# A change to a kernel

A Trainium2 kernel in raw Bass. Each change is traced through the code before it is run; then its result is given, and at the end why.

## The inputs

From the reference program:

~~~python
D_MODEL = 1024
BATCH = 1
SEQ = 512
DEPTH = 2
CHUNK = 64
RMS_EPS = 1e-6
DN_WIDTH = D_MODEL // 2
DN_DHEAD = 128
DN_HEADS = DN_WIDTH // DN_DHEAD
DN_CONV = 4
SA_WIDTH = D_MODEL // 4
SA_DHEAD = 64
SA_HEADS = SA_WIDTH // SA_DHEAD
SA_DKV = SA_DHEAD
IDX_HEADS = 4
IDX_DHEAD = 64
IDX_TOPK_MAX = 256
Q_BLOCK = 128
HG_WIDTH = D_MODEL // 4
HG_DHEAD = 64
HG_HEADS = HG_WIDTH // HG_DHEAD
D_MIX = DN_WIDTH + SA_WIDTH + HG_WIDTH
D_FF = 2816
FFN_CONV = 3
SPLIT_SIZES = (DN_WIDTH, DN_WIDTH, DN_WIDTH, DN_WIDTH, DN_HEADS, DN_HEADS,
               SA_WIDTH, SA_DKV, SA_DKV, IDX_HEADS * IDX_DHEAD, IDX_DHEAD, IDX_HEADS,
               HG_WIDTH, HG_WIDTH, HG_WIDTH, HG_WIDTH)
D_IN = sum(SPLIT_SIZES)
SPLIT_POINTS = tuple(int(p) for p in np.cumsum(SPLIT_SIZES)[:-1])
HEAD_DIM = 64
LRU_WIDTH = D_MODEL // 2
LRU_BLOCKS = LRU_WIDTH // HEAD_DIM
SB_HEADS = D_MODEL // 256
FOX_HEADS = D_MODEL // 256
SB_WIDTH = SB_HEADS * HEAD_DIM
CONV_WIDTH = 4
LRU_C = 8.0
def setup_inputs(seed=0):
    out = dict(first_inputs(seed))
    for name, value in second_inputs(seed + 1).items():
        if name != "x":
            out[name + "_2"] = value
    return out
def setup_inputs(seed=0):
    import zlib
    import numpy as np
    out = dict(_drawn_inputs(seed))
    spreads = {}
    factors = {'hg_lb': 7.337,
     'hg_norm': 2.996,
     'b_fgate_2': 34.216,
     'conv_b_2': 2.889,
     'b_rgate_2': 57.214,
     'b_igate_2': 32.888,
     'g_qk_2': 3.513}
    for name, (base, spread) in spreads.items():
        noise = np.random.default_rng([zlib.crc32(name.encode()), seed]).standard_normal(out[name].shape)
        drawn = base * np.exp(spread * noise) if base else spread * noise
        out[name] = __import__('jax').numpy.asarray(drawn.astype(out[name].dtype))
    for name, factor in factors.items():
        out[name] = (out[name] * factor).astype(out[name].dtype)
    return out
~~~

## The kernel

This version passes the check below. Parts that the changes do not touch are left out, as marked.

~~~python
from contextlib import ExitStack, contextmanager
import concourse.bass as bass
from concourse import mybir
F32 = mybir.dt.float32
F32R = mybir.dt.float32r
I32 = mybir.dt.int32
ALU = mybir.AluOpType
ACT = mybir.ActivationFunctionType
AX = mybir.AxisListType.X
P = 128
T = 512
NT = T // P
D = 1024
KD = D // P
# ... lines 15 to 42 left out
ADA = 9 * D
ADA_W = 384
NA = ADA // ADA_W // 2
AJ = ADA_W // P
# ... lines 47 to 74 left out
B_TAP, B_DNC, B_DNN, B_HGN, B_LB = 0, 2 * NF, 2 * NF + 48, 2 * NF + 49, 2 * NF + 50
A2_G, A2_ADA = 0, 24
B2_CW, B2_CB, B2_BR, B2_BI, B2_LAM, B2_GM, B2_QK, B2_C = 0, 16, 20, 24, 28, 32, 40, 42
class Event:
    def __init__(self, nc, ctx, name):
        self.sem = ctx.enter_context(nc.semaphore(name))
        self.name = name
        self.seen = {}
    def restart(self, key):
        self.seen[key] = [0, 0]
    def next(self, eng, n=1):
        at = self.seen.setdefault(id(eng), [0, 0])
        at[1] += n
        eng.wait_ge(self.sem, at[0] + at[1])
    def ring(self, eng, depth):
        at = self.seen.setdefault(id(eng), [0, 0])
# ... lines 91 to 101 left out
def loop(eng, times, per):
    base = {}
    for e in per:
        at = e.seen.setdefault(id(eng), [0, 0])
        base[e] = at[0] + at[1]
    with eng.Fori(0, times) as i:
        for e, n in per.items():
            e.seen[id(eng)] = [i * n + base[e], 0]
        yield i
        for e, n in per.items():
            assert e.seen[id(eng)][1] == n, (e.name, e.seen[id(eng)][1], n)
    for e, n in per.items():
        e.seen[id(eng)] = [base[e] + times * n, 0]
def program(nc, a, out):
    ctx = ExitStack()
    with ctx:
        def sb(name, *shape, dt=F32):
            return ctx.enter_context(nc.sbuf_tensor(name, list(shape), dt))
        def ev(name):
            return Event(nc, ctx, name)
        ps = ctx.enter_context(nc.psum_tensor("ps", [P, 8, 512], F32))
        xT = sb("xT", P, KD, T)
        at_h = (nc.sbuf_base + 31) // 32 * 32
        hT = sb("hT", P, KD, T)
# ... lines 126 to 136 stand in the diff
        negtri = sb("negtri", P, P)
        negones = sb("negones", P, P)
        strict = sb("strict", P, P)
        causaladd = sb("causaladd", P, T)
        chunkadd = sb("chunkadd", P, P)
        reset = sb("reset", P, T)
        hsel = sb("hsel", P, 4, P)
        epsc = sb("epsc", P, 1)
# ... lines 145 to 150 stand in the diff
        tiny = sb("tiny", 4, 2, 8)
        head = sb("head", 4, 8)
        lbs = sb("lbs", P, 2, 2)
        lb = sb("lb", P, 3, 2)
# ... lines 155 to 161 left out
        at_a = (nc.sbuf_base + 31) // 32 * 32
        arena = sb("arena", P, AN)
        def rounded(name, at_, *shape):
            return nc.alloc_sbuf_tensor_at(name, [P, *shape], F32R, offset=at_a + 4 * at_)
# ... lines 166 to 290 left out
        PAST = (5, 6)
# ... lines 292 to 301 left out
        s_raw = ev("s_raw")
        s_turn = ev("s_turn")
        h_sum = ev("h_sum")
        h_hi = ev("h_hi")
        small_hi = ev("small_hi")
# ... lines 307 to 312 stand in the diff
        const_ready = ev("const_ready")
        rows_clear = ev("rows_clear")
        xt_done = ev("xt_done")
        xt_copied = ev("xt_copied")
        pt_done = ev("pt_done")
# ... lines 318 to 324 left out
        dve_order = ev("dve_order")
        act_order = ev("act_order")
        pool_order = ev("pool_order")
# ... lines 328 to 333 left out
        sq_used = ev("sq_used")
        std_done = ev("std_done")
        rec_done = ev("rec_done")
# ... lines 337 to 464 left out
        def _(sp):
# ... lines 466 to 468 left out
            def slot(halves, i=None):
# ... lines 470 to 475 left out
                for dst, src in halves(p):
                    sp.dma_start(dst, src).then_inc(w_loaded[p].sem, 16)
# ... lines 478 to 483 left out
            def ffn(up, down):
                with sp.Fori(0, NF // 2) as i:
                    for j in range(2):
                        slot(lambda p: [(wring[:, p, h, :, :],
                                         up[:, :, bass.ds(i * (2 * P) + (j * P + h * F), P)])
# ... lines 489 to 501 left out
            def at_layer(src, l):
                return src[bass.ds(l, 1)].rearrange("l p k f -> (l p) k f")
# ... lines 504 to 508 left out
            def rows(dst, src, part):
                sp.dma_start(dst, src).then_inc(p_loaded[part].sem, 16)
            def rows_1a(l, part):
                A = prow[:, 0, l, 0, :]
                fc = a["ffn_conv"][l].rearrange("t (j p) -> (t j) p", p=P)
                rows(A[A_TAP:A_G, :], fc[0:4 * NF, :], part)
                for n, key in enumerate(("g_mix_pre", "g_mix_post", "g_ffn_pre", "g_ffn_post")):
                    rows(A[A_G + 8 * n:A_G + 8 * n + 8, :], a[key][l].rearrange("(k p) -> k p", p=P), part)
            def rows_1b(l, part):
                B = prow[:, 0, l, 1, :]
                fc = a["ffn_conv"][l].rearrange("t (j p) -> (t j) p", p=P)
                rows(B[B_TAP:B_DNC, :], fc[4 * NF:6 * NF, :], part)
                rows(B[B_DNC:B_DNN, :], a["dn_conv"][l].rearrange("t (j p) -> (t j) p", p=P), part)
                rows(B[B_DNN:B_DNN + 1, :], a["dn_norm"][l:l + 1, :], part)
                for h in range(2):
                    rows(B[B_HGN:B_HGN + 1, 64 * h:64 * h + 64], a["hg_norm"][l:l + 1, :], part)
                rows(B[B_LB:B_LB + 4, :], a["hg_lb"].rearrange("l (j p) -> (l j) p", p=P), part)
                rows(tiny[:, l, 0:1], a["dn_a_log"][l].rearrange("(h o) -> h o", o=1), part)
                rows(tiny[:, l, 1:2], a["dn_dt_bias"][l].rearrange("(h o) -> h o", o=1), part)
                rows(tiny[:, l, 2:3], a["b_fgate_2"][l].rearrange("(h o) -> h o", o=1), part)
            def rows_2(l, part):
                A, B = prow[:, 1, l, 0, :], prow[:, 1, l, 1, :]
                rows(A[A2_G:A2_G + 24, :], a["g_norm_2"][l].rearrange("j (k p) -> (j k) p", p=P), part)
                rows(A[A2_ADA:A2_ADA + 72, :], a["b_ada_2"][l].rearrange("(k p) -> k p", p=P), part)
                rows(B[B2_CW:B2_CW + 16, :], a["conv_w_2"][l].rearrange("t (j p) -> (t j) p", p=P), part)
                for at_, key in ((B2_CB, "conv_b_2"), (B2_BR, "b_rgate_2"), (B2_BI, "b_igate_2"),
                                 (B2_LAM, "lru_lambda_2"), (B2_GM, "g_mix_out_2")):
                    n = 8 if at_ == B2_GM else 4
                    rows(B[at_:at_ + n, :], a[key][l].rearrange("(k p) -> k p", p=P), part)
                for h in range(2):
                    rows(B[B2_QK:B2_QK + 2, 64 * h:64 * h + 64], a["g_qk_2"][l], part)
                rows(B[B2_C:B2_C + 8, :], a["c_2"].rearrange("b (k p) -> (b k) p", p=P), part)
            rows_1a(0, 0)
            for l in range(DEPTH):
# ... lines 543 to 563 left out
                ffn(at_layer(up1, l), dn1[bass.ds(l, 1)].rearrange("l f d -> (l f) d"))
            for l in range(DEPTH):
                begin(l * (SLOTS_2 // 2) + DEPTH * SLOTS_1 // 2)
                up = [up2[bass.ds(l, 1), j].rearrange("l p k f -> (l p) k f") for j in range(2)]
                dn = [dn2[bass.ds(l, 1), j].rearrange("l f d -> (l f) d") for j in range(2)]
# ... lines 569 to 584 left out
        def _(g):
            for ap, v in ((prow[:], 0.0), (ident[:], 0.0), (ones[:], 1.0), (bdones[:], 0.0), (level[:], 0.0),
                          (negtri[:], -1.0), (negones[:], -1.0), (strict[:], 1.0), (causaladd[:], 0.0),
                          (chunkadd[:], 0.0), (reset[:], 1.0), (hsel[:], 0.0), (epsc[:], EPS), (stair[:], 0.0), (rstd[:], 1.0)):
                g.memset(ap, v).then_inc(rows_clear.sem, 1)
            rows_clear.next(g, 15)
            def select(v, op, fill, base, ch, pat):
                g.affine_select(out=v, in_=v, compare_op=op, fill=fill, base=base,
                                pattern=pat, channel_multiplier=ch).then_inc(pool_order.sem, 1)
                pool_order.next(g)
            def put(ap, v):
                g.memset(ap, v).then_inc(pool_order.sem, 1)
                pool_order.next(g)
            select(ident[:], ALU.not_equal, 1.0, 0, 1, [[-1, P]])
            g.sem_inc(const_ready.sem, 1)
            put(stair[:, 31:32], 1.0)
            for h in range(2):
                put(bdones[64 * h:64 * h + 64, 64 * h:64 * h + 64], 1.0)
            g.tensor_copy(chunkmin[:], bdones[:]).then_inc(pool_order.sem, 1)
            pool_order.next(g)
            select(chunkmin[:], ALU.is_ge, 0.0, 0, -1, [[1, P]])
            g.tensor_scalar(chunkmin[:], chunkmin[:], -1.0, -NEG, ALU.add, ALU.mult).then_inc(pool_order.sem, 1)
            pool_order.next(g)
            for i, L in enumerate(LEVELS):
# ... lines 609 to 627 left out
            def conditioning(src, col):
                for n in range(NA * KD):
                    i, m = n_ada[0], n % KD
                    n_ada[0] += 1
                    if i >= 2:
                        g.wait_ge(ada_step.sem, i - 1)
                    at_ = n // KD * ADA_W
                    g.dma_start(wada[:, i % 2, :], src[:, m, bass.ds(col + at_, ADA_W)])\
                        .then_inc(ada_loaded[i % 2].sem, 16)
            def low_parts(o, lo, ks):
                for n, k in enumerate(ks):
                    g.wait_ge(o_hi.sem, n + 1)
                    g.tensor_tensor(lo[:, k, :], o[:, k, :], hh[:, k, :].bitcast(F32), ALU.subtract)\
                        .then_inc(o_lo.sem, 1)
            for l in range(DEPTH):
                for n in range(POOL_SPLITS):
                    p, h = (11 + n // 2) % 2, n % 2
                    if n == POOL_SPLITS - 2:
# ... lines 646 to 650 left out
                        for m in range(BY_POOL, HG_ITEMS):
                            L = LEVELS[m // 2]
                            x = hb[m % 2].rearrange("p (n c) -> p n c", c=2 * L)
                            g.wait_ge(hg_qk.sem, 2 * (m - 1))
                            g.tensor_tensor(he[m % 2].rearrange("p (n c) -> p n c", c=2 * L), x,
                                            x[:, :, L - 1:L].broadcast_to([P, T // (2 * L), 2 * L]), ALU.subtract)\
                                .then_inc(hg_sub.sem, 1)
                    g.wait_ge(w_hi.sem, l * TILES_1 + 21 + n)
                    g.tensor_tensor(wl[:, h, :, :], wring[:, p, h, :, :], wh[:, h, :, :].bitcast(F32), ALU.subtract)\
# ... lines 660 to 665 left out
            for l in range(DEPTH):
                g.dma_start(wsm[:, :, :], w2[bass.ds(l, 1)].rearrange("l p k f -> (l p) k f")[:, :, FXF:FXF + 4])\
# ... lines 668 to 670 left out
                for n, key in enumerate(("w_rgate_2", "w_igate_2")):
                    for o in range(2):
                        g.wait_ge(h_ready.sem, DEPTH * 2 * KD + l * 3 * KD + 2 * KD)
                        src = a[key][bass.ds(l, 1)].rearrange("l (j e) i o -> e i (l j) o", e=2)[o]
# ... lines 675 to 692 left out
                for n in range(2):
                    g.wait_ge(w_hi.sem, DEPTH * TILES_1 + l * TILES_2 + 3 * NF + 21 + n)
                    g.tensor_tensor(wl[:, n, :, :], wring[:, 0, n, :, :], wh[:, n, :, :].bitcast(F32), ALU.subtract)\
# ... lines 696 to 702 left out
        def _(s):
            link = Order(s, act_order)
            n_sq = [0]
            n_norm = [0]
            place = [0, 0, 0]
            n_split = [0]
            mm_done.seen[id(s)] = [0, 1]
            def begin(turns):
                for x in in_mixers:
                    x.restart(id(s))
# ... lines 713 to 726 left out
            def raw(dst, b, tiles_behind):
                at_ = mm_done.seen[id(s)]
                s.wait_ge(mm_done.sem, at_[0] + at_[1] - tiles_behind)
                s.activation(dst, ps[:, b, :], ACT.Copy).then_inc(v_raw.sem, 1)
                s.drain().then_inc(mm_free.sem, 1)
            def parts(shift=None):
                for k in range(KD):
# ... lines 734 to 736 left out
                    else:
                        s.activation(hh[:, k, :], sq[:, k % 4, :], ACT.Identity, bias=shift(k))\
# ... lines 739 to 744 left out
                if layer:
                    s.wait_ge(mixers_clear.sem, layer)
            def square(src):
                if n_sq[0] >= 4:
# ... lines 749 to 766 stand in the diff
                if k >= 4:
                    s.wait_ge(sq_used.sem, n_sq[0] + k - 3)
                s.activation(sq[:, sum_slot(k), :], src, ACT.Square).then_inc(sq_ready.sem, 1)
                if k == KD - 1:
                    n_sq[0] += KD
            def wide_norm(srcs, before=None, summed=False):
                for k, src in enumerate(srcs):
                    if before:
                        before(k)
                    if summed:
                        sum_square(k, src)
                    else:
                        square(src)
                s.wait_ge(sq_used.sem, n_sq[0])
                s.activation(std[0:NT, 0:P], ps[0:NT, 7, 0:P], ACT.Sqrt, bias=epsc[0:NT, 0:1], scale=1.0 / D)\
                    .then_inc(nr_std.sem, 1)
            def row_root(b, N, cols, n):
                s.wait_ge(sq_used.sem, n_sq[0])
                link(s.activation(std[0:N, 0:cols], ps[0:N, b, 0:cols], ACT.Ln, bias=epsc[0:N, 0:1], scale=1.0 / n))
                s.activation(rstd[0:N, 0:cols], std[0:N, 0:cols], ACT.Exp, scale=-0.5).then_inc(nr_done.sem, 1)
            def softmax(lgb, prb, mxb, smb, pTb, beside=None):
                def exp(i):
# ... lines 789 to 792 left out
                    s.activation(prb[:, i % 4, 0:K], lgb[:, i % 4, 0:K], ACT.Exp, scale=-1.0,
                                 bias=mxb[:, i % 4:i % 4 + 1], accum_out=smb[:, i % 4, 0:1])\
# ... lines 795 to 809 left out
            def up_weight(i, j, h):
                at_ = P + B_TAP + h * NF + j
                return par[:, :, :].rearrange("p a b -> p (a b)")[:, bass.ds(i * 2 + at_, 1)]
            def ffn(func, conv_first, after=None):
                s.preload_act_table(func)
                def tap(i, j, h):
                    if conv_first:
                        act_ready.ring(s, 2) if h == 0 else None
                        s.activation(conv[:, h, j, :], ps[:, 2 * j + h, :], ACT.Copy, scale=up_weight(i, j, h))\
# ... lines 819 to 831 left out
                per = {mm_done: 4, act_ready: 2}
                if conv_first:
                    per[act_in] = 2
                pairs(0, None)
                with loop(s, NF // 2 - 2, per) as i:
# ... lines 837 to 845 left out
            def gates_softplus(dst, tmp, bias):
                link(s.activation(tmp[0:4, :], dst[0:4, :], ACT.Abs))
                link(s.activation(tmp[0:4, :], tmp[0:4, :], ACT.Exp, scale=-1.0))
            s.preload_act_table_set("sqrt_and_others")
            s.wait_ge(rows_clear.sem, 15)
            for n in range(NT):
                if n % 2 == 0:
                    s.wait_ge(x_loaded[n // 2].sem, 16)
                link(s.activation(hT[:, 2 * n:2 * n + 2, :].rearrange("p a b -> p (a b)"), xs[:, n, :], ACT.Square,
                                  accum_out=std[:, n:n + 1]))
            s.activation(std[:, NT:2 * NT], std[:, 0:NT], ACT.Sqrt, bias=epsc[:, 0:1], scale=1.0 / D)\
                .then_inc(nr_std.sem, 1)
            for l in range(DEPTH):
# ... lines 859 to 881 left out
                def tap(j):
                    if j >= 2:
                        s.wait_ge(silu_done.sem, j - 1)
                    s.activation(cbuf[:, j % 2, :], ps[:, j % 4, :], ACT.Copy,
                                 scale=par[:, 1, B_DNC + 36 + j:B_DNC + 37 + j]).then_inc(conv_tap.sem, 1)
# ... lines 887 to 917 left out
                s.wait_ge(sq_used.sem, n_sq[0])
                s.activation(std[0:32, 0:P], ps[0:32, 7, 0:P], ACT.Sqrt, bias=epsc[0:32, 0:1])\
                    .then_inc(std_done.sem, 1)
# ... lines 921 to 929 left out
                s.activation(gtmp[0:4, :], gtmp[0:4, :], ACT.Ln, bias=1.0).then_inc(g_soft.sem, 1)
# ... lines 931 to 937 left out
                for q in range(2):
                    s.activation(hk[q], hk_in[q], ACT.Copy, scale=lb[:, 1, q:q + 1]).then_inc(act_order.sem, 1)
# ... lines 940 to 942 left out
                def decay(m):
# ... lines 944 to 947 left out
                    s.activation(he[m % 2], he[m % 2], ACT.Exp, scale=-1.0).then_inc(hg_exp.sem, 1)
                def parted(m):
# ... lines 950 to 957 left out
                    dst = qm[m % 2].rearrange("p (n h c) -> p n h c", h=2, c=c)
                    for h in range(2):
                        s.activation(dst[:, :, h, :], src.rearrange("p (n c) -> p n c", c=c), ACT.Copy,
                                     scale=bdones[:, 64 * h:64 * h + 1]).then_inc(hg_ke.sem, 1)
# ... lines 962 to 970 left out
                def uw(h, *keys):
                    for key in keys:
                        s.wait_ge(dn_p.sem, dn_count(*key))
                        src = ps[:, dn_bank(*key), :]
                        if key[0] == "U":
                            dst = dnT[:, 8 + key[1], :]
                        else:
                            dst = dnT[:, 4 + 2 * key[1]:6 + 2 * key[1], :]\
                                .rearrange("p h (n e c) -> p h n e c", n=NT, e=2)[:, :, :, key[2], :]
                            src = src.rearrange("p (h n c) -> p h n c", h=2, n=NT)
                        s.activation(dst, src, ACT.Copy).then_inc(dn_a.sem, 1)
# ... lines 982 to 1014 left out
                def deviation(N, cols, n):
                    s.wait_ge(sq_used.sem, n_sq[0])
                    s.wait_ge(rec_done.sem, n_norm[0])
                    n_norm[0] += 1
                    s.activation(std[0:N, 0:cols], ps[0:N, 7, 0:cols], ACT.Sqrt, bias=epsc[0:N, 0:1], scale=1.0 / n)\
                        .then_inc(std_done.sem, 1)
# ... lines 1021 to 1053 left out
            for l in range(DEPTH):
# ... lines 1055 to 1064 left out
                def down_square(d):
                    if d == 1:
                        link(s.activation(hgw[:, 0:4], par[:, 1, B2_LAM:B2_LAM + 4], ACT.Abs))
                        s.activation(hgw[:, 4:8], hgw[:, 0:4], ACT.Exp, scale=-1.0).then_inc(g_abs.sem, 1)
# ... lines 1069 to 1079 left out
                def gate(j):
# ... lines 1081 to 1087 left out
                    s.activation(lr_t[j], lr_t[j], ACT.Tanh, scale=hgw[:, 12 + j:13 + j]).then_inc(lr_tanh.sem, 1)
                for n in range(3, 21):
# ... lines 1090 to 1092 left out
                    if n == 4:
# ... lines 1094 to 1096 left out
                        s.activation(ftmp[0:4, :], ftmp[0:4, :], ACT.Ln, bias=1.0).then_inc(ff_ln.sem, 1)
# ... lines 1098 to 1104 left out
                    if n == 17:
                        for j in range(4):
                            lr_rec.next(s)
                            s.activation(lr_t[j], lr_t[j], ACT.Sqrt).then_inc(lr_root.sem, 1)
# ... lines 1109 to 1184 left out
        def _(pe):
# ... lines 1186 to 1188 left out
            n_sq = [0]
            n_norm = [0]
# ... lines 1191 to 1265 left out
            def norm_part(k, n, lhsT=None):
                sq_ready.next(pe)
                if k == 0 and n_norm[0]:
                    pe.wait_ge(std_done.sem, n_norm[0])
                pe.matmul(ps[:, 7, :], ones[:, 0:P] if lhsT is None else lhsT, sq[:, n_sq[0] % 4, :],
                          start=k == 0, stop=k == n - 1).then_inc(sq_used.sem, 1)
                n_sq[0] += 1
                if k == n - 1:
                    n_norm[0] += 1
            def norm(n, lhsT=None):
                for k in range(n):
                    norm_part(k, n, lhsT)
            def row_norms(n):
                for m in range(n):
                    stair_part(m, n)
                n_norm[0] += 1
            def stair_part(m, n):
                R = NT * n
                sq_ready.next(pe)
                if m == 0 and n_norm[0]:
                    pe.wait_ge(std_done.sem, n_norm[0])
                for t in range(NT):
                    j = NT * m + t
                    i = pe.matmul(ps[0:R, 7, 0:P], stair[:, 31 - j:31 - j + R],
                                  sq[:, n_sq[0] % 4, t * P:(t + 1) * P], start=j == 0, stop=j == R - 1)
                i.then_inc(sq_used.sem, 1)
                n_sq[0] += 1
            def row_casts(first, last):
                pe.wait_ge(rec_done.sem, n_norm[0])
                for m in range(first, last):
                    bc_used.ring(pe, 3)
                    for t in range(NT):
                        j = NT * m + t
                        i = pe.matmul(ps[:, 1 + m % 3, t * P:(t + 1) * P], ident[:, j:j + 1].broadcast_to([P, P]),
                                      rstd[:, 0:P], start=True, stop=True)
# ... lines 1301 to 1337 left out
            def row_part(b, k, n):
                sq_ready.next(pe)
                if k == 0 and n_norm[0]:
                    pe.wait_ge(std_done.sem, n_norm[0])
                for t in range(NT):
                    m = pe.matmul(ps[0:NT, b, 0:P], stair[:, 31 - t:31 - t + NT],
                                  sq[:, n_sq[0] % 4, t * P:(t + 1) * P],
                                  start=k == 0 and t == 0, stop=k == n - 1 and t == NT - 1)
                m.then_inc(sq_used.sem, 1)
                n_sq[0] += 1
            def total_parts(b):
                pe.wait_ge(sq_used.sem, n_sq[0] + KD - 2)
                if n_norm[0]:
                    pe.wait_ge(std_done.sem, n_norm[0])
                for j, slot in enumerate((0, sum_slot(KD - 1))):
# ... lines 1353 to 1357 left out
                    m.then_inc(sq_used.sem, 1)
                n_sq[0] += KD
# ... lines 1360 to 1367 left out
                row_cast(6)
            def row_cast(b):
                nr_done.next(pe)
                for t in range(NT):
                    m = pe.matmul(ps[:, b, t * P:(t + 1) * P], ident[:, t:t + 1].broadcast_to([P, P]),
# ... lines 1373 to 1382 stand in the diff
                    for k in ks:
                        m = pe.transpose(ps[:, 4 + n, k % 4 * P:(k % 4 + 1) * P], xT[:, k, n * P:(n + 1) * P], ident[:])
                    if ks[-1] % 4 == 3:
                        m.then_inc(out_tr.sem, 1)
            def ffn(ada=False, squares=True, last=False):
                first_tiles()
                for j in range(2):
# ... lines 1390 to 1396 stand in the diff
                        if ada and j == 1:
                            conditioned(i)
                place[1] += NF
                for n in range(NF):
                    w = parts_ready()
# ... lines 1402 to 1422 left out
                    if ada and n == 1:
                        conditioned(NA - 2)
                    if ada and n == 12:
                        conditioned(NA - 1)
# ... lines 1427 to 1447 left out
            for n in range(NT):
                m = pe.matmul(ps[:, 6, n * P:(n + 1) * P], rstd[:, n:n + 1].broadcast_to([P, P]), ident[:],
# ... lines 1450 to 1453 left out
            for l in range(DEPTH):
# ... lines 1455 to 1499 left out
                n_norm[0] += 1
# ... lines 1501 to 1504 left out
                pe.wait_ge(mm_free.sem, mm_free.seen[id(pe)][0] + mm_free.seen[id(pe)][1] + 2)
                def beside(i):
                    m = i // 2
                    if i % 2 and m < 8:
                        if m == 0:
                            pe.wait_ge(v_copied.sem, 1)
                            pe.wait_ge(rec_done.sem, n_norm[0])
# ... lines 1512 to 1712 left out
                pe.wait_ge(rec_done.sem, n_norm[0])
# ... lines 1714 to 1719 left out
                def sums(q):
# ... lines 1721 to 1725 left out
                    i.then_inc(sq_used.sem, 1)
# ... lines 1727 to 1744 left out
                pe.wait_ge(rec_done.sem, n_norm[0])
# ... lines 1746 to 1755 left out
            for l in range(DEPTH):
# ... lines 1757 to 1762 left out
                def column_sums(m):
                    sq_ready.next(pe)
                    if m == 0:
                        pe.wait_ge(std_done.sem, n_norm[0])
# ... lines 1767 to 1770 left out
                    i.then_inc(sq_used.sem, 1)
# ... lines 1772 to 1817 left out
                def scores(h):
                    q = h // 2
                    if h == 0:
                        at = mm_free.seen[id(pe)]
# ... lines 1822 to 1825 left out
                    for b in range(NT):
                        N = T - b * P
                        pe.matmul(ps[:, b, 0:N], sbk[:, h, b * P:(b + 1) * P], sbq[:, q, b * P:T],
                                  start=True, stop=True).then_inc(sb_z.sem, 1)
                def past(m):
                    h, b = m // NT, m % NT
                    N, q, at = T - b * P, h // 2, PAST[m % 2]
# ... lines 1833 to 1838 left out
                    pe.matmul(ps[:, at, 0:N], sbk[:, h, b * P:(b + 1) * P], sbq[:, q, b * P:T], start=True, stop=False)
                    for j in range(b, NT):
                        i = pe.matmul(ps[:, at, (j - b) * P:N], negtri[:] if j == b else negones[:],
                                      Ls[h % 2][:, j, 0:T - j * P], start=False, stop=j == NT - 1)
                    i.then_inc(sb_p.sem, 1)
                def breaks(m):
                    h, b = m // NT, m % NT
                    N, r = T - b * P, 64 * (h % 2)
# ... lines 1847 to 1851 left out
                    pe.matmul(ps[r:r + 64, 7, b * P:T], vtok[:, b, h * 64:h * 64 + 64], wsb[:, b, 0:N],
# ... lines 1853 to 1895 left out
        def _(v):
            link = Order(v, dve_order)
            mm_done.seen[id(v)] = [0, 1]
            def begin(first_bank):
                for x in in_mixers:
                    x.restart(id(v))
# ... lines 1902 to 1910 left out
            n_sq = [0]
            half = [0, 0]
            def split(whole=False):
# ... lines 1914 to 1917 left out
                v.tensor_tensor(wl[:, w, :, :], wring[:, p, h, :, :], wh[:, w, :, :].bitcast(F32), ALU.subtract)\
# ... lines 1919 to 1921 left out
                    half[:] = [1 - p, 0]
                else:
                    half[1] = 1
            def filled(n=1):
# ... lines 1926 to 1936 stand in the diff
                rec_done.next(v)
            def factors(m):
                bc_done.next(v)
                return ps[:, 1 + m % 3, :]
            def sum_add(k):
                v.wait_ge(sq_ready.sem, n_sq[0] + k + 1)
                if k > 1:
                    v.wait_ge(sq_used.sem, n_sq[0] + k - 1)
                v.tensor_tensor(sq[:, 0, :], sq[:, 0, :], sq[:, sum_slot(k), :], ALU.add).then_inc(sq_used.sem, 1)
                if k == KD - 2:
                    n_sq[0] += KD
            def wide_root(splits=0, columns=False):
                v.drain()
                nr_std.next(v)
                if columns:
                    v.reciprocal(rstd[:, 0:NT], std[:, NT:2 * NT]).then_inc(nr_done.sem, 1)
                else:
                    v.reciprocal(rstd[0:NT, 0:P], std[0:NT, 0:P]).then_inc(nr_done.sem, 1)
# ... lines 1955 to 1957 left out
            def pre_norm(g, shift=None, splits=0, columns=False):
                wide_root(splits, columns)
                def low(k):
                    h_hi.next(v)
                    if shift is None:
                        i = v.tensor_tensor(hl[:, k, :], sq[:, k % 4, :], hh[:, k, :].bitcast(F32), ALU.subtract)
                    else:
                        i = v.scalar_tensor_tensor(hl[:, k, :], sq[:, k % 4, :], shift(k), hh[:, k, :].bitcast(F32),
                                                   ALU.add, ALU.subtract)
# ... lines 1967 to 1974 left out
            def post_norm(y, g, splits=0):
                wide_root(splits)
                for k in range(KD + 1):
                    if k < KD:
                        v.scalar_tensor_tensor(y[:, k, :], y[:, k, :], g(k), ps[:, 6, :], ALU.mult, ALU.mult)\
                            .then_inc(dve_order.sem, 1)
                    if k:
                        dve_order.next(v)
# ... lines 1983 to 1985 left out
            def last_low_parts(o, lo):
                for k in (6, 7):
                    v.wait_ge(o_hi.sem, k + 1)
                    v.tensor_tensor(lo[:, k, :], o[:, k, :], hh[:, k, :].bitcast(F32), ALU.subtract)
                v.drain().then_inc(mix_ready.sem, 1)
            def taps(dst, b, w, n, bias=None):
                if bias is None:
                    link(v.tensor_scalar(dst, ps[:, b, :], w(n - 1), None, ALU.mult))
                else:
                    link(v.tensor_scalar(dst, ps[:, b, :], w(n - 1), bias, ALU.mult, ALU.add))
                for s_ in range(1, n):
                    i = v.scalar_tensor_tensor(dst[:, s_:T], ps[:, b, 0:T - s_], w(n - 1 - s_), dst[:, s_:T],
# ... lines 1998 to 2003 left out
            def softmax(lgb, prb, mxb, smb, mask, dst, beside=None):
# ... lines 2005 to 2012 left out
                def scale(i):
                    K = (i // 4 + 1) * P
                    at_exp.next(v)
                    link(v.reciprocal(smb[:, i % 4, 1:2], smb[:, i % 4, 0:1]))
                    v.tensor_scalar(prb[:, i % 4, 0:K], prb[:, i % 4, 0:K], smb[:, i % 4, 1:2], None, ALU.mult)\
                        .then_inc(at_norm.sem, 1)
                def take_out(i):
# ... lines 2020 to 2022 left out
                    v.tensor_copy(dst[r:r + 64, h // 2, t * P:(t + 1) * P], ps[r:r + 64, b, 0:P])\
                        .then_inc(at_out.sem, 1)
                for i in range(20):
                    if i < 16:
                        top(i)
                    if 1 <= i < 17:
                        scale(i - 1)
# ... lines 2030 to 2033 left out
            def conditioning():
# ... lines 2035 to 2038 left out
                ada_step.ring(v, 1)
                if k == 0:
                    i = v.tensor_scalar(ada_sum[:, :], wada[:, 0, :], cact[:, 0:1], None, ALU.mult)
                else:
                    if k == KD - 1:
                        ada_used.ring(v, 1)
# ... lines 2045 to 2050 stand in the diff
                    o = A_TAP + 2 * NF * s_ + h * NF + j
                    return par[:, :, :].rearrange("p a b -> p (a b)")[:, bass.ds(i * 2 + o, 1)]
                def later(i, j, h):
                    act_tap.next(v)
                    b, dst = filled(), conv[:, h, j, :]
                    link(v.scalar_tensor_tensor(dst[:, 1:T], ps[:, b, 0:T - 1], w(i, j, h, 1), dst[:, 1:T],
                                                ALU.mult, ALU.add))
                    v.scalar_tensor_tensor(dst[:, 2:T], ps[:, b, 0:T - 2], w(i, j, h, 0), dst[:, 2:T],
                                           ALU.mult, ALU.add)
                    free()
                def parted(i, j):
                    k = bass.ds(i * (2 * T) + j * T, T)
                    link(v.tensor_copy(ah[:, k], conv[:, 0, j, :]))
                    v.tensor_tensor(al[:, k], conv[:, 0, j, :], ah[:, k].bitcast(F32), ALU.subtract)\
# ... lines 2065 to 2069 left out
                def pairs(i, before=None, last=False):
                    for j in range(2):
                        if conv_first:
# ... lines 2073 to 2077 left out
                            if j or before is not None:
                                product(i if j else before, 1 - j)
# ... lines 2080 to 2091 left out
                            split(whole=last and j == 1)
                            beside()
                            parted(i, j)
                            beside()
                per = {mm_done: 4, w_hi: 4, dve_order: 4, act_gelu: 2}
# ... lines 2097 to 2102 stand in the diff
                    pairs(i + 1, i)
                if ada:
                    n_ada[0] += KD * (NF // 2 - 3)
                pairs(NF // 2 - 1, NF // 2 - 2, True)
                if conv_first:
                    product(NF // 2 - 1, 1)
                v.drain()
                for n in range(NF):
# ... lines 2111 to 2119 left out
                                v.wait_ge(out_tr.sem, m + 1)
                                v.tensor_copy(result[:, m, 0:HALF], ps[:, 4 + m, :]).then_inc(out_cp.sem, 1)
                    if n + 2 < NF:
                        split(whole=True)
                    if 2 <= n < 2 + KD:
# ... lines 2125 to 2131 stand in the diff
            v.tensor_copy(par[:, 0, :], pall[:, 0, 0, 0, :]).then_inc(pt_copied.sem, 1)
            for i in range(2 * NT):
                n, o = i // 2, i % 2
                v.wait_ge(xt_done.sem, i + 1)
                v.tensor_copy(xT[:, 4 * o:4 * o + 4, n * P:(n + 1) * P],
# ... lines 2137 to 2143 left out
            def rest_of_rows():
# ... lines 2145 to 2153 left out
                for o in range(2):
                    v.tensor_tensor(hgw[:, 4 + 2 * o:6 + 2 * o], hgw[:, 2 * o:2 * o + 2], hgw[:, 12:14], ALU.subtract)
                v.drain().then_inc(pt_copied.sem, 1)
            def bounds():
                v.wait_ge(c_act.sem, 2)
                link(v.tensor_tensor(hgw[:, 12:14], hgw[:, 8:10], hgw[:, 10:12], ALU.add))
                link(v.reciprocal(hgw[:, 12:14], hgw[:, 12:14]))
# ... lines 2161 to 2164 left out
                v.tensor_tensor(lbs[:, 0, :], hgw[:, 4:6], hgw[:, 4:6], ALU.subtract)
                v.tensor_tensor(lbs[:, 1, :], hgw[:, 14:16], hgw[:, 4:6], ALU.subtract)
                v.drain()
                lower_bounds(0)
            for l in range(DEPTH):
# ... lines 2170 to 2240 left out
                for j in range(12):
                    conv_tap.next(v)
                    b, dst = filled(), cbuf[:, j % 2, :]
# ... lines 2244 to 2263 left out
                def turned(b, dst):
                    v_turn.next(v)
                    v.tensor_copy(dst, ps[:, b, :].rearrange("p (n c) -> p n c", n=NT)).then_inc(v_copied.sem, 1)
# ... lines 2267 to 2300 left out
                def exponent(m):
                    if m >= BY_POOL:
                        return
                    L = LEVELS[m // 2]
# ... lines 2305 to 2318 left out
                def selected(m):
# ... lines 2320 to 2322 left out
                    if m < HG_ITEMS:
                        i, q = m // 2, m % 2
                        L, src = LEVELS[i], ps[:, GRAM[q], :]
                        dst = Ah[q].rearrange("p n (h b o c) -> p (n h) b o c", h=2, o=2, c=L)
# ... lines 2327 to 2392 left out
                for i in range(1, 6):
# ... lines 2394 to 2398 left out
                    for p in range(2):
# ... lines 2400 to 2402 left out
                        v.tensor_tensor(pair(Rm, p), pair(Rm, p), src, ALU.subtract).then_inc(dn_v.sem, 1)
# ... lines 2404 to 2432 left out
                for c in range(NC):
                    r, n, par_ = C * (c % 2), c // 2, c % 2
                    for g_ in range(2):
                        rc_ws.next(v)
                        v.tensor_tensor(u[r:r + C, par_, 2 * g_:2 * g_ + 2, :],
                                        dnT[r:r + C, 8 + 2 * g_:10 + 2 * g_, n * P:(n + 1) * P],
                                        ps[r:r + C, 1 + g_, 0:2 * P].rearrange("p (h c) -> p h c", h=2),
                                        ALU.subtract).then_inc(rc_u.sem, 1)
# ... lines 2441 to 2498 left out
                v.reciprocal(rstd[:, 0:16], std[:, 0:16]).then_inc(rec_done.sem, 1)
# ... lines 2500 to 2526 left out
            for l in range(DEPTH):
# ... lines 2528 to 2582 left out
                def recurrence():
                    for j in range(4):
# ... lines 2585 to 2587 left out
                        v.reciprocal(lr_a[j], lr_a[j]).then_inc(lr_rec.sem, 1)
                        yield
                        lr_sig.next(v)
                        v.tensor_tensor(lr_i[j], lr_i[j], uT[:, j, :], ALU.mult).then_inc(dve_order.sem, 1)
                        yield
                        dve_order.next(v)
                    for j in range(4):
# ... lines 2595 to 2598 left out
                        v.tensor_tensor(lr_t[j], lr_t[j], lr_i[j], ALU.mult).then_inc(dve_order.sem, 1)
# ... lines 2600 to 2613 left out
                def fx_norm(m):
                    dst, src = fxq if m < 2 else fxk, fxraw[:, m, :]
# ... lines 2616 to 2671 left out
                def raw(h, b):
                    N = T - b * P
                    sb_sp.next(v)
                    v.scalar_tensor_tensor(Ls[h % 2][:, b, 0:N], ps[:, b, 0:N], 0.0, sbt[:, b, 0:N], ALU.max, ALU.add)                        .then_inc(sb_used.sem, 1)
# ... lines 2676 to 2678 left out
                def least(m):
                    N = T - m % NT * P
# ... lines 2681 to 2683 left out
                    v.tensor_scalar(wsb[:, m % NT, 0:N], ps[:, PAST[m % 2], 0:N], 0.0, None, ALU.min)                        .then_inc(sb_min.sem, 1)
# ... lines 2685 to 2790 left out
~~~

## The check

Each version is built for the chip and then run in the instruction-level simulator with its race detector on. The run must end, and the outputs must be finite and agree with the reference within bounds. A version can fail by a data race, a semaphore race, a deadlock, NaN or inf, wrong values, a read of memory that it has not written, or a refusal by the build. The simulator fills memory that was never written with NaN and refuses most reads of bytes that still belong to an earlier tile. The race detector takes semaphore waits and drains, with what follows from them, as order. Queue order serves between TensorE's matmuls and transposes, except in the row-tile case below; on another engine it does not order a compute instruction's write after an earlier compute instruction's read, whatever the distance. It also counts as data races, when nothing orders them, two engines on one PSUM bank and 32-partition quadrant, reads included; two matmuls from different row tiles of one tiling mode into one bank and quadrant; and two Pool instructions in which different Q7 cores both read or both write the same 16 partitions, the cores being counted from each operand's start partition. A wait on an engine's compute instruction covers its earlier compute instructions. Most reads of SBUF or PSUM bytes last written under another tensor's name are refused, padding included.

## Change 1, to the kernel above

~~~diff
--- before.py
+++ after.py
@@ -126,11 +126,13 @@
         hh = nc.alloc_sbuf_tensor_at("hh", [P, KD, T], F32R, offset=at_h)
         wring = sb("wring", P, 2, 2, 8, P)
         sq = sb("sq", P, 4, T)
-        std = sb("std", P, T)
-        rstd = sb("rstd", P, T)
+        std = sb("std", P, P)
+        rstd = sb("rstd", P, P)
         ident = sb("ident", P, P)
         stair = sb("stair", P, 63)
+        at_o = (nc.sbuf_base + 31) // 32 * 32
         ones = sb("ones", P, 512)
+        ones_r = nc.alloc_sbuf_tensor_at("ones_r", [P, 512], F32R, offset=at_o)
         bdones = sb("bdones", P, P)
         chunkmin = sb("chunkmin", P, P)
         level = sb("level", P, 6, P)
@@ -145,6 +147,8 @@
         wada = sb("wada", P, 2, ADA_W)
         ada_sum = sb("ada_sum", P, ADA_W)
         ada_out = sb("ada_out", P, ADA_W)
+        ada_hi = sb("ada_hi", P, ADA_W, dt=F32R)
+        ada_lo = sb("ada_lo", P, ADA_W, dt=F32R)
         mods = sb("mods", P, 2, ADA // P)
         pall = sb("pall", P, 2, 2, 2, P)
         par = sb("par", P, 2, P)
@@ -307,6 +311,7 @@
         ada_loaded = [ev("ada_loaded0"), ev("ada_loaded1")]
         ada_step = ev("ada_step")
         ada_used = ev("ada_used")
+        ada_parts = ev("ada_parts")
         small_lo = ev("small_lo")
         x_loaded = [ev("x_loaded0"), ev("x_loaded1")]
         p_loaded = [ev("p_first"), ev("p_second"), ev("p_rest")]
@@ -749,18 +754,6 @@
                     s.wait_ge(sq_used.sem, n_sq[0] - 3)
                 s.activation(sq[:, n_sq[0] % 4, :], src, ACT.Square).then_inc(sq_ready.sem, 1)
                 n_sq[0] += 1
-            def norm(srcs, n, before=None, rows=False):
-                for k, src in enumerate(srcs):
-                    if before:
-                        before(k)
-                    square(src)
-                s.wait_ge(sq_used.sem, n_sq[0])
-                if n_norm[0]:
-                    s.wait_ge(rec_done.sem, n_norm[0])
-                n_norm[0] += 1
-                R, N = (NT * len(srcs), P) if rows else (P, T)
-                s.activation(std[0:R, 0:N], ps[0:R, 7, 0:N], ACT.Sqrt, bias=epsc[0:R, 0:1], scale=1.0 / n)\
-                    .then_inc(std_done.sem, 1)
             def sum_square(k, src):
                 if k == 0:
                     s.wait_ge(sq_used.sem, n_sq[0])
@@ -1373,10 +1366,11 @@
                                   rstd[:, 0:P], start=True, stop=True)
                 m.then_inc(nr_cast.sem, 1)
             def conditioned(n):
-                ada_step.next(pe, KD)
+                ada_parts.next(pe)
                 for j in range(AJ):
-                    m = pe.matmul(ps[:, 5, bass.ds(n * AJ + j, 1)], ada_out[:, j * P:(j + 1) * P], ones[:, 0:1],
-                                  start=True, stop=True)
+                    col = ps[:, 5, bass.ds(n * (2 * AJ) + 2 * j, 2)]
+                    pe.matmul(col, ada_hi[:, j * P:(j + 1) * P], ones_r[:, 0:2], start=True, stop=False)
+                    m = pe.matmul(col, ada_lo[:, j * P:(j + 1) * P], ones_r[:, 0:2], start=False, stop=True)
                 m.then_inc(ada_used.sem, 1)
             def out_part(ks):
                 for n in range(NT):
@@ -1390,7 +1384,7 @@
                     tile()
                 per = {mm_free: 4, w_lo: 4}
                 if ada:
-                    per[ada_step] = KD
+                    per[ada_parts] = 1
                 with loop(pe, NF // 2 - 1, per) as i:
                     for j in range(4):
                         tile()
@@ -1926,11 +1920,6 @@
                 mm_done.next(v, n)
                 n_mm[0] += n
                 return (n_mm[0] - 1) % 4
-            def root():
-                v.drain()
-                std_done.next(v)
-                v.reciprocal(rstd[:, :], std[:, :]).then_inc(rec_done.sem, 1)
-                rec_done.next(v)
             def row_roots(n):
                 std_done.next(v)
                 v.reciprocal(rstd[0:NT * n, 0:P], std[0:NT * n, 0:P]).then_inc(rec_done.sem, 1)
@@ -2045,6 +2034,12 @@
                     i = v.scalar_tensor_tensor((ada_out if k == KD - 1 else ada_sum)[:, :], wada[:, k % 2, :],
                                                cact[:, k:k + 1], ada_sum[:, :], ALU.mult, ALU.add)
                 i.then_inc(ada_step.sem, 1)
+                if k == KD - 1:
+                    done = ada_step.seen[id(v)]
+                    v.wait_ge(ada_step.sem, done[0] + done[1])
+                    link(v.tensor_copy(ada_hi[:, :], ada_out[:, :]))
+                    v.tensor_tensor(ada_lo[:, :], ada_out[:, :], ada_hi[:, :].bitcast(F32), ALU.subtract)\
+                        .then_inc(ada_parts.sem, 1)
             def ffn(dst, evicted, conv_first=False, ada=False, squares=True, last=False):
                 beside = conditioning if ada else lambda: None
                 def w(i, j, h, s_):
@@ -2097,6 +2092,7 @@
                 if conv_first:
                     per[act_tap], per[dve_order] = 4, 8
                 if ada:
+                    per[dve_order] += 1
                     per.update({ada_loaded[0]: 4 * 16, ada_loaded[1]: 4 * 16, ada_step: KD, ada_used: 1})
                 pairs(0)
                 with loop(v, NF // 2 - 2, per) as i:
@@ -2125,7 +2121,7 @@
                         beside()
                     if ada and n == 18:
                         v.wait_ge(ada_used.sem, n_ada[0] // KD)
-                        v.tensor_copy(dst, ps[:, 5, 0:AJ * NA])
+                        v.tensor_copy(dst, ps[:, 5, 0:2 * AJ * NA:2])
                 mm_done.seen[id(v)][1] += NF
             v.wait_ge(pt_done.sem, 1)
             link(v.tensor_copy(pall[:, 0, 0, 0, :], ps[:, 4, 0:P]))
~~~

### Trace

1. The diff in its order.
- `std` and `rstd` shrink from [P, 512] to [P, 128].
- `at_o` is taken before `ones`, and `ones_r` (F32R, [P, 512]) is placed at that offset.
- `ada_hi` and `ada_lo` (F32R, [P, 384]) are added.
- The event `ada_parts` is added.
- `norm` is removed from the ScalarE program.
- `conditioned(n)` waits on `ada_parts`, and issues two matmuls per j into two columns of bank 5.
- The PE loop table swaps `ada_step: KD` for `ada_parts: 1`.
- `root` is removed from the VectorE program.
- VectorE conditioning gains a wait on `ada_step`, a copy to `ada_hi` and a subtract to `ada_lo`.
- `per[dve_order]` grows by one when `ada`.
- The read-out of bank 5 becomes `0:2 * AJ * NA:2`.

2. Space. `std` and `rstd` each give back 384 * 4 = 1536 bytes, 3072 together. `ada_hi` and `ada_lo` each take 384 * 4 = 1536, 3072 together. The net is zero. `ones_r` is placed over `ones`, in the way that `hh` is placed over `hT`.

3. Does any use of `std` or `rstd` pass column 127? Printed ones include `std[0:NT, 0:P]`, `std[0:32, 0:P]`, `std[:, NT:2 * NT]`, `rstd[:, 0:16]`, `rstd[0:NT * n, 0:P]` and `rstd[:, 0:P]`. All end by 128. `deviation(N, cols, n)` takes `cols` from callers that are left out, so that one cannot be settled; no printed line exceeds the size.

4. Removed blocks. `norm` took waits on `sq_used` and `rec_done` and one increment of `std_done`; `root` took `std_done.next`, and one increment and wait of `rec_done`. These go together, as producer and consumer of one normalisation. Whether a left-out line still calls either is not visible.

5. Alignment of the alias. `stair` has 63 * 4 = 252 bytes, so the base after it may be off a 32-byte multiple. `at_o` rounds up to 32, the formula of `at_a`. `arena` and the names from `rounded` rely on that same rounding. `ones_r` therefore covers the bytes of `ones`.

6. Trip counts. NA = 9216 // 384 // 2 = 12, AJ = 3, KD = 8. `pairs` runs NF // 2 times; the PE loop makes NF // 2 - 1 trips and then handles NA - 2 and NA - 1. With conditioned index NA - 2 = 10 following the loop's 0..9, NF // 2 is 11. VectorE runs 8 steps per pair: pair 0, nine loop trips, pair 10, so 11 groups; the twelfth is in the down part through `beside()`. `ada_parts` reaches 12, and PE takes 10 + 2 = 12. The counts match.

7. Is the wait on `ada_step` one that can be met? `ada_step.ring(v, 1)` ran at the start of the step. The body of `ring` is left out, but the loop table requires KD counts per trip and `conditioning` shows that call once per step, so it advances the count. At k = 7 of the first group the count is 8 and the instruction just issued gives the eighth increment: `i.then_inc(ada_step.sem, 1)` stands before the wait. In a middle trip `done[0]` carries i * 8 + base, and the sum again names its own increment. No hang.

8. Is `dve_order` balanced? One group adds one `link`, on the copy to `ada_hi`. Each loop trip holds one k = 7, and `per[dve_order] += 1` follows the assignment of 8 under `conv_first`. The table gives 4 + 1 or 8 + 1. The subtract increments `ada_parts` instead and is not linked. This closes.

9. Read after write on VectorE. The Trainium skill, on VectorE's DRAIN, says that it does not make a same-engine read-after-write safe. The copy reads `ada_out` after the new wait on `ada_step`; the subtract reads `ada_hi` after `link`. Both are covered.

10. Write after read. PE no longer reads `ada_out`, while VectorE's copy and subtract now do. Can the next group's k = 7 write of `ada_out` race with them? The subtract increments `ada_parts`, PE waits on it, PE's last matmul increments `ada_used`, and VectorE does `ada_used.ring(v, 1)` before writing again. That chain also covers PE's reads of `ada_hi` and `ada_lo`. `ada_sum` rewritten at k = 0 comes after the completed wait of k = 7. No race is found.

11. PSUM columns. For n = 0 the pairs are 0-1, 2-3, 4-5; n = 5 gives 30 to 35; n = 11 gives 66 to 71. The read takes 0, 2, ..., 70, which is 36 = AJ * NA elements, as before. Each `start=True` matmul is followed at once by its `start=False` partner on the same columns. The skill's PSUM page says that `first_mm` clears bits over the bank and not data, so finished columns keep their sums and each low part adds to its high part. The read still waits on `ada_used`. Arithmetic is sound: high plus low times one.

12. Operands. `ada_hi` and `ada_lo` are written under their own F32R names by VectorE, with [128, 128] stationary slices from SBUF. `ones_r[:, 0:2]` is the moving operand in SBUF and the output is fp32 in PSUM. Engine and memory are legal.

13. Who writes `ones_r` before its first read? The name is new in this diff, so no untouched left-out line can name it. Its occurrences in the diff are the allocation and the two matmul operands. The bytes are filled by the Pool list entry `(ones[:], 1.0)` through `g.memset(ap, v)`, under the name `ones`. The check refuses most reads of bytes last written under another tensor's name.

14. Does the existing aliasing show a way out? `hh` shares bytes with `hT`, but the ScalarE line `s.activation(hh[:, k, :], sq[:, k % 4, :], ...)` writes it under its own name before it is read. Where a plain view is meant, the code uses `.bitcast(F32)` on the same tensor. `ones_r` is a separate tensor at a fixed offset and has neither. The suspicion stands.

15. When is it met? At the first `conditioned` call, in the first `ffn` with `ada`, PE passes `ada_parts` at 1 and issues `pe.matmul(col, ada_hi[:, j * P:(j + 1) * P], ones_r[:, 0:2], start=True, stop=False)`. The high-part matmul already reads the alias. This does not depend on the schedule.

16. Weighing. The counts, the orders, the columns and the space close. The certain fault is the read of `ones_r`, whose bytes were only ever written as `ones`. A possible rival is a builder check on F32R operands whose producer did not round them; no printed line establishes such a refusal, and the Trainium skill does not say. The forecast is a refused read of another tensor's bytes at the first conditioning matmul.

Verdict before the run: it reads memory that it has not written, or goes out of bounds (chance of passing: 9 in 100).

### Result

The version read memory that it had not written, or went out of bounds.

~~~text
RuntimeError: Attempt to read data for sbuf tensor ones_r_50 (id: 16) accessed memory that's potentially conflicting with
  - ones (line 119, 
~~~

## Trying a fix

Step 13 found this fault: the refused read is of `ones_r_50` (id: 16), and the conflicting entry is `ones`, with its line 119; the message is cut there. The repair must write `ones_r` under its own name, in bytes apart from `ones`.

~~~diff
--- before.py
+++ after.py
@@ -131,7 +131,6 @@
         ident = sb("ident", P, P)
         stair = sb("stair", P, 63)
-        at_o = (nc.sbuf_base + 31) // 32 * 32
         ones = sb("ones", P, 512)
-        ones_r = nc.alloc_sbuf_tensor_at("ones_r", [P, 512], F32R, offset=at_o)
+        ones_r = sb("ones_r", P, 2, dt=F32R)
         bdones = sb("bdones", P, P)
         chunkmin = sb("chunkmin", P, P)
@@ -2125,4 +2124,6 @@
                 mm_done.seen[id(v)][1] += NF
             v.wait_ge(pt_done.sem, 1)
+            v.wait_ge(rows_clear.sem, 15)
+            v.tensor_copy(ones_r[:, :], ones[:, 0:2])
             link(v.tensor_copy(pall[:, 0, 0, 0, :], ps[:, 4, 0:P]))
             v.tensor_copy(par[:, 0, :], pall[:, 0, 0, 0, :]).then_inc(pt_copied.sem, 1)
~~~

VectorE now fills `ones_r` itself, after `rows_clear` reaches 15, so Pool's `ones` is complete. TensorE's wait on `ada_parts` names a later VectorE instruction and so covers the copy. No count changes. The two columns add 8 bytes per partition, perhaps 32 with alignment, to a change that was otherwise neutral; a full SBUF is the main risk. A fault in the later conditioning steps, hidden until now, is the other. Chance of passing: 77 in 100.

The patched version passed the check.

The pass confirms the cause: with its own two columns, written by VectorE under its own name, `ones_r` is read without refusal. The extra storage fitted, and no hidden fault showed. This cures what the check objects to. Given up are the shared storage and the wide view; no reader of more than two columns is printed. That the repair must use bytes apart from `ones` was too strong: a bitcast view of `ones` itself would also keep the name, but whether the build takes it as an F32R operand was not tried. Whether the explicit `rows_clear` wait was needed was not tested alone, and the patched version was not run on a chip.

## Why change 1 failed

The deciding rule comes from the check, not from the arithmetic: most reads of bytes last written under another tensor's name are refused, whatever value they hold. The passing kernel was safe because `conditioned` read `ones[:, 0:1]`, the very name that Pool's `g.memset(ap, v)` had written.

On a chip the alias holds the memset's 1.0, and the code itself reads F32R tensors as fp32 through `.bitcast(F32)`. The passing kernel read `ones[:, 0:1]` in `conditioned` without a race, and the new wait on `ada_parts` names a later VectorE instruction than the old wait on `ada_step` did. So only the checker appears to object; not run on a chip.

The trace in hindsight. The forecast was right, and by the real cause. Step 13 decided it by asking who wrote `ones_r` under that name; step 14 set `hh` apart from it by its own write. Recounted: 12 groups, 10 + 2 waits on PE, column pairs ending at 70-71, 36 elements read out, 3072 bytes freed and 3072 taken.

One step is incomplete. Step 3 treats `deviation` as the only use it cannot settle, but the printed `row_root(b, N, cols, n)` also indexes `std[0:N, 0:cols]` and `rstd[0:N, 0:cols]` with a `cols` whose callers are not printed. Step 7 inferred the effect of `ring` from the loop table, its body being left out.

The pass of the patched version, with the other edits of change 1 unaltered, supports steps 6 to 11 in the simulator. It also shows that the F32R rival of step 16 is no obstacle where VectorE's copy writes the F32R operand; for the alias itself it settles nothing.

To carry over. When a change reads an existing buffer through a new tensor that overlaps it, check for each read, under either name, that the last write of those bytes was made under the name that is read; this check refuses most reads otherwise, even where the bytes hold the right value.
